# A change to a kernel

A Trainium2 kernel in Tile. Each change is traced through the code before it is run; then its result is given, and at the end why.

## The inputs

From the reference program:

~~~python
D_MODEL = 2048
BATCH = 1
SEQ = 256
DEPTH = 2
GRID_W = 64
EPS = 1e-6
ROPE_THETA = 10000.0
MIX_HALF = D_MODEL // 2
GLA_DV = 128
GLA_DK = GLA_DV // 2
GLA_HEADS = MIX_HALF // GLA_DV
GLA_LOWRANK = 16
GLA_TAU = 16.0
GLA_CHUNK = 64
NA_DH = 128
NA_HEADS = MIX_HALF // NA_DH
NA_KH = 8
NA_KW = 16
SSD_INNER = MIX_HALF
SSD_HEADDIM = 64
SSD_HEADS = SSD_INNER // SSD_HEADDIM
SSD_GROUPS = 2
SSD_STATE = 128
SSD_CONV = 5
SSD_CHUNK = 128
SSD_CONV_DIM = SSD_INNER + 2 * SSD_GROUPS * SSD_STATE
SWA_DH = 128
SWA_HEADS = MIX_HALF // SWA_DH
SWA_KV_HEADS = SWA_HEADS // 4
SWA_WINDOW = 128
SWA_BLOCK = 128
FFN_HIDDEN = -(-8 * D_MODEL // (3 * 256)) * 256
N_EVEN = (DEPTH + 1) // 2
N_ODD = DEPTH // 2
EVEN_SPLITS = (GLA_HEADS * GLA_DK, GLA_HEADS * GLA_DK, GLA_HEADS * GLA_DV, GLA_HEADS * GLA_DV,
               2 * GLA_LOWRANK, NA_HEADS * NA_DH, NA_HEADS * NA_DH, NA_HEADS * NA_DH)
EVEN_IN = sum(EVEN_SPLITS)
EVEN_MIX = GLA_HEADS * GLA_DV + NA_HEADS * NA_DH
def setup_inputs(seed: int = 0) -> dict:
    key = jax.random.key(seed)
    ks = jax.random.split(key, 24)
    f32 = jnp.float32
    def nrm(k, shape, scale):
        return jax.random.normal(k, shape, f32) * scale
    ne, no = N_EVEN, N_ODD
    dt0 = jnp.exp(jax.random.uniform(ks[17], (no, 2, SSD_HEADS), f32,
                                     minval=math.log(1e-3), maxval=math.log(1e-1)))
    return {
        'x': nrm(ks[0], (BATCH, SEQ, D_MODEL), 1.0),
        'norm_gains': 1.0 + nrm(ks[1], (DEPTH, 4, D_MODEL), 0.05),
        'ffn_w_gate': nrm(ks[2], (DEPTH, D_MODEL, FFN_HIDDEN), D_MODEL ** -0.5),
        'ffn_w_up': nrm(ks[3], (DEPTH, D_MODEL, FFN_HIDDEN), D_MODEL ** -0.5),
        'ffn_w_down': nrm(ks[4], (DEPTH, FFN_HIDDEN, D_MODEL), FFN_HIDDEN ** -0.5),
        'even_w_in': nrm(ks[5], (ne, D_MODEL, EVEN_IN), D_MODEL ** -0.5),
        'even_w_out': nrm(ks[6], (ne, EVEN_MIX, D_MODEL), EVEN_MIX ** -0.5),
        'gla_w_decay': nrm(ks[7], (ne, 2, GLA_LOWRANK, GLA_HEADS * GLA_DK), GLA_LOWRANK ** -0.5),
        'gla_b_decay': nrm(ks[8], (ne, 2, GLA_HEADS * GLA_DK), 0.1),
        'gla_norm': 1.0 + nrm(ks[9], (ne, GLA_HEADS * GLA_DV), 0.05),
        'na_rpb': nrm(ks[10], (ne, NA_HEADS, 2 * NA_KH - 1, 2 * NA_KW - 1), 0.1),
        'odd_w_in': nrm(ks[11], (no, D_MODEL, ODD_IN), D_MODEL ** -0.5),
        'odd_w_out': nrm(ks[12], (no, ODD_MIX, D_MODEL), ODD_MIX ** -0.5),
        'ssd_conv_w': nrm(ks[13], (no, SSD_CONV, SSD_CONV_DIM), SSD_CONV ** -0.5),
        'ssd_conv_b': nrm(ks[14], (no, SSD_CONV_DIM), 0.02),
        'ssd_dt_bias': dt0 + jnp.log(-jnp.expm1(-dt0)),
        'ssd_a_log': jnp.log(jax.random.uniform(ks[15], (no, 2, SSD_HEADS), f32, minval=1.0, maxval=16.0)),
        'ssd_d': 1.0 + nrm(ks[16], (no, SSD_HEADS), 0.1),
        'ssd_norm': 1.0 + nrm(ks[18], (no, SSD_INNER), 0.05),
        'swa_sink': nrm(ks[19], (no, SWA_HEADS), 0.5),
    }
def setup_inputs(seed=0):
    import zlib
    import numpy as np
    out = dict(_drawn_inputs(seed))
    spreads = {}
    factors = {'ssd_conv_b': 3.598, 'swa_sink': 29.378}
    for name, (base, spread) in spreads.items():
        noise = np.random.default_rng([zlib.crc32(name.encode()), seed]).standard_normal(out[name].shape)
        drawn = base * np.exp(spread * noise) if base else spread * noise
        out[name] = __import__('jax').numpy.asarray(drawn.astype(out[name].dtype))
    for name, factor in factors.items():
        out[name] = (out[name] * factor).astype(out[name].dtype)
    return out
~~~

## The kernel

This version passes the check below. Parts that the changes do not touch are left out, as marked.

~~~python
from collections import deque
import numpy as np
import concourse.bass as bass
import concourse.tile as tile
from concourse import mybir
F32 = mybir.dt.float32
F32R = mybir.dt.float32r
U8 = mybir.dt.uint8
AF = mybir.ActivationFunctionType
ALU = mybir.AluOpType
AX = mybir.AxisListType
PSUM = bass.MemoryType.PSUM
P = 128
D = 2048
T = 256
HID = 5632
EPS = 1e-6
NEG = -1.0e30
GRID = 64
CH = 2048
NBLK = HID // 512
PAIRS = [(0, 1), (2, 3), (4, 5), (6, 7), (8, 9)]
LONE = 10
LVLS = (64, 32, 16, 8, 4, 2, 1)
RPW = 64
PREP = 200
TLSIM = True
NORM = 400
RATE0, WIDTH0 = 1.0, 5
RATE1, WIDTH1 = .9, 6
NCHUNK = 298
NQUAD = 80
AHEAD, SETTLE = 2, 4
LAG = 2
PSTT, PADD, PY, AY = (1, 2), True, True, 1
SY = 2
XMODE, MULP = ("ddpd", "daaa", "dadd"), True
PROG = ("X0 X1 p p X2 q X3 T0 q G0 T1 q G1 q T2 L0 p L1 x1 T3 x2 x3 G2 p p L2 G3 x0 p L3",
        "", "t0 t1 g0 l0 g1 t2 l1 g2 t3 l2 g3 l3")
START = ("T0 T1 G0 G1 L0 p L1", "t0", "g0 t1 l0 g1 l1", "p", "T2 T3 G2 G3 L2 t2 L3 t3", "g2 l2 g3 l3")
CONST_PARTS = {
    "ca": (("ident", (128,)), ("gT", (4, 16))),
    "cb": (("wdec", (512,)), ("bdec", (2, 4)), ("gnT", (8,)), ("nawin", (64,))),
    "cc": (("swm", (2, 256)), ("ropet", (2, 2, 128))),
    "cd": (("tri", (2, 128)), ("convw", (12, 5)), ("convb", (12,)), ("dtb", (1,)),
           ("alog", (1,)), ("dskip", (16,)), ("sink", (8,)), ("snT", (8,))),
}
def constants():
    i = np.arange(P)
    lv = np.zeros((P, len(LVLS) + 1, P), np.float32)
    for j, h in enumerate(LVLS):
        blk, half = i // (2 * h), (i // h) % 2
        lv[:, j] = (blk[:, None] == blk[None, :]) & (half[:, None] != half[None, :])
    lv[:, len(LVLS)] = np.eye(P, dtype=np.float32)
    c = np.arange(GRID)
    st = np.clip(c - 8, 0, GRID - 16)
    inside = (c[None, :] >= st[:, None]) & (c[None, :] < st[:, None] + 16)
    nawin = np.where(np.tile(inside, (2, 1))[::-1], 0.0, NEG).astype(np.float32)
# ... lines 59 to 61 left out
    half = 64
# ... lines 63 to 72 left out
class Trunk:
    def __init__(self, tc, dr, out, stage=99):
        self.tc, self.nc, self.dr, self.out, self.stage = tc, tc.nc, dr, out, stage
        self.plan = []
        self.pending = deque()
        self.bg = []
        self.early = deque()
        self.hooks, self.mid = deque(), deque()
        self.lag = 2 * LAG
        self.nraw = 0
        self.rate, self.width, self.credit = 1.0, 3, 0.0
        self.n = 0
        self.pinned = {}
        self.pinning = ()
        self.ready = deque()
        self.tight = False
        self.splan, self.sraw, self.squeue = [], {}, deque()
    def nm(self, s):
        self.n += 1
        return f"{s}_{self.n}"
    def slot(self, shape, dt=F32, nm="s4"):
        return self.s4.tile(shape, dt, tag="s4", name=self.nm(nm))
    def tmp(self, shape, dt=F32, nm="t2"):
        return self.t2.tile(shape, dt, tag="t2", name=self.nm(nm))
    def mtmp(self, shape, dt=F32, nm="t2m"):
        return self.t2m.tile(shape, dt, tag="t2m", name=self.nm(nm))
    def small(self, shape, nm="sm", tag="sm"):
        return self.smp.tile(shape, F32, tag=tag, name=self.nm(nm))
    def mx(self, shape=(P, 512), nm="mx"):
        return self.pmx.tile(list(shape), F32, tag="mx", name=self.nm(nm))
    def spawn(self, gen):
        self.bg.append(gen)
    def step(self):
        for g in self.bg[:self.width]:
            if next(g, self) is self:
                self.bg.remove(g)
    def tick(self, n=1.0):
        self.credit += n * self.rate
        while self.credit >= 1.0:
            self.credit -= 1.0
            self.step()
    def until(self, cond):
        while not cond():
            self.step()
    def load_half(self):
        c = slice(self.nraw % 2 * 1024, self.nraw % 2 * 1024 + 1024)
        with self.tc.high_priority():
            raw = self.raw.tile([P, 1024], F32, tag="raw", name=self.nm("raw"))
            self.tc.keep_in_program_order(
                self.nc.sync.dma_start(out=raw, in_=self.dr["wstream"][self.nraw // 2][:, c]))
        self.nraw += 1
        self.early.append(raw)
    def chunk(self, kind, name, idx, k0, n0):
        if self.hooks and len(self.plan) == self.hooks[0][0]:
            self.hooks.popleft()[1]()
        self.plan.append((kind, name, idx, k0, n0))
        while len(self.ready) < 2:
            self.prep()
        n = 2 if kind == "A" else 8
        return [tuple(v.rearrange("p (k n) -> p k n", k=n) for v in self.ready.popleft()) for _ in range(2)]
    def prep(self):
        while len(self.early) < 4 and self.nraw < 2 * NCHUNK:
            self.load_half()
        if not self.early:
            return
        self.ready.append(self.halves(self.early.popleft()))
    def halves(self, src):
        nc = self.nc
        with self.tc.high_priority(offset=PREP):
            hi = self.whi.tile([P, 1024], F32R, tag="whi", name=self.nm("whi"))
            self.pin(nc.scalar.copy(hi, src))
            lo = self.wlo.tile([P, 1024], F32R, tag="wlo", name=self.nm("wlo"))
            self.pin(nc.vector.tensor_sub(lo, src, hi.bitcast(F32)))
        return hi, lo
    def push(self, *f):
        self.pending.extend(f)
        while len(self.pending) > self.lag:
            self.pending.popleft()()
    def flush(self):
        while self.pending:
            self.pending.popleft()()
    def unit_a(self, chunks, xk, evac):
        nc = self.nc
        last = len(chunks) - 1
        ps = {}
        def part(t, ci, w, kt0, half):
            if ci == 0 and half == 0:
                ps[t] = self.pacc.tile([P, 512], F32, tag="acc", name=self.nm("acc"))
            for k in (2 * half, 2 * half + 1):
                wh, wl = w[half]
                xh, xl = xk(kt0 + k, t)
                s, e = ci == 0 and k == 0, ci == last and k == 3
                self.pin(nc.tensor.matmul(ps[t], xh, wh[:, k % 2], start=s, stop=False))
                self.pin(nc.tensor.matmul(ps[t], xh, wl[:, k % 2], start=False, stop=False))
                self.pin(nc.tensor.matmul(ps[t], xl, wh[:, k % 2], start=False, stop=e))
            if ci == last and half:
                evac(t, ps[t])
            self.tick(0.5)
        if self.tight:
            self.flush()
        for ci, (name, idx, k0, n0, kt0) in enumerate(chunks):
            w = self.chunk("A", name, idx, k0, n0)
            if self.tight:
                for half in range(2):
                    part(0, ci, w, kt0, half)
                    part(1, ci, w, kt0, half)
                continue
            for half in range(2):
                part(0, ci, w, kt0, half)
                if self.mid:
                    self.mid.popleft()()
            self.push(*(lambda h=h, ci=ci, w=w, kt0=kt0: part(1, ci, w, kt0, h) for h in range(2)))
    def unit_b(self, name, idx, n0, xt, kind="B"):
        nc = self.nc
        self.flush()
        w = self.chunk(kind, name, idx, 0, n0)
        ps = self.pacc.tile([P, T], F32, tag="acc", name=self.nm("accb"))
        for kt in range(16):
            wh, wl = w[kt // 8]
            xh, xl = xt[0][kt // 4][:, kt % 4, :], xt[1][kt // 4][:, kt % 4, :]
            nc.tensor.matmul(ps, wh[:, kt % 8], xh, start=kt == 0, stop=False)
            nc.tensor.matmul(ps, wh[:, kt % 8], xl, start=False, stop=False)
            nc.tensor.matmul(ps, wl[:, kt % 8], xh, start=False, stop=kt == 15)
            if kt % 8 == 7:
                self.tick()
        return ps
    def new_xt(self, n=4, nm="xt"):
        return ([self.slot([P, 4, T], F32R, nm + "h") for _ in range(n)],
                [self.slot([P, 4, T], F32R, nm + "l") for _ in range(n)])
    @staticmethod
    def xk(xt):
        def f(kt, t):
            sl = slice(t * P, (t + 1) * P)
            return xt[0][kt // 4][:, kt % 4, sl], xt[1][kt // 4][:, kt % 4, sl]
        return f
    def split(self, ps, hi, lo, gcol=None, tmp=None):
        nc = self.nc
        if gcol is not None:
            t = (tmp or self.tmp)([P, 4, P], nm="gx")
            nc.vector.tensor_tensor(out=t, in0=ps, in1=gcol.unsqueeze(2).broadcast_to([P, 4, P]), op=ALU.mult)
            ps = t
        nc.scalar.copy(hi, ps)
        nc.vector.tensor_sub(lo, ps, hi.bitcast(F32))
    def pin(self, ins):
        eng = ins.ins.engine
        if str(eng).split(".")[-1] in self.pinning:
            if eng in self.pinned:
                self.tc.add_manual_dep(ins.ins, self.pinned[eng], mybir.DependencyInfo(
                    mybir.DependencyClass.NoSync, mybir.DependencyReason.DATA), reason="order")
            self.pinned[eng] = ins.ins.name
        return ins
    def transpose4(self, src):
        ps = self.mx([P, 4, P], "tp")
        for j in range(4):
            self.pin(self.nc.tensor.transpose(ps[:, j, :], src[:, j * P:(j + 1) * P], self.ident))
        return ps
    def rstd(self, ssp, n, dim, out, eps=EPS):
        nc = self.nc
        if n > 1:
            s = self.small([P, 1], "ss")
            nc.vector.reduce_sum(out=s, in_=ssp, axis=AX.X)
        else:
            s = ssp
        m = self.small([P, 1], "ms")
        nc.vector.tensor_scalar(out=m, in0=s, scalar1=1.0 / dim, scalar2=eps, op0=ALU.mult, op1=ALU.add)
        nc.gpsimd.tensor_tensor(out=out, in0=m, in1=self.mhalf, op=ALU.pow)
    def sumsq(self, src, acc):
        j = self.junk.tile([P, 512], mybir.dt.bfloat16, tag="junk", name=self.nm("sq"))
        self.nc.scalar.activation(j, src, AF.Square, accum_out=acc)
    def begin_norm(self, li, gi):
        nc = self.nc
        xt = ([None] * 4, [None] * 4)
        rs = [None, None]
        ssp = [None, None]
        gain = self.gT[:, li * 2 + gi // 2]
        def piece(t, j, src):
            if xt[0][j] is None:
                xt[0][j], xt[1][j] = self.slot([P, 4, T], F32R, "xth"), self.slot([P, 4, T], F32R, "xtl")
            if j == 0:
                ssp[t] = self.small([P, 4], "nss", "nss")
                rs[t] = self.keep.tile([P, 1], F32, tag="nrs", bufs=4, name=self.nm("nrs"))
            sl = slice(t * P, (t + 1) * P)
            hi, lo = xt[0][j][:, :, sl], xt[1][j][:, :, sl]
            with self.tc.high_priority(offset=NORM):
                ps = self.transpose4(src)
            yield
            with self.tc.high_priority(offset=NORM):
                gx = self.tmp([P, 4, P], nm="gx")
                self.pin(nc.vector.tensor_tensor(out=gx, in0=ps, in1=gain[:, 4 * j:4 * j + 4].unsqueeze(2)
                                                 .broadcast_to([P, 4, P]), op=ALU.mult))
                self.pin(nc.scalar.copy(hi, gx))
            yield
            with self.tc.high_priority(offset=NORM):
                self.pin(nc.vector.tensor_sub(lo, gx, hi.bitcast(F32)))
            self.sumsq(src, ssp[t][:, j:j + 1])
            if j == 3:
                self.rstd(ssp[t], 4, D, rs[t])
        return xt, rs, piece
    def rstd_rows(self, rs):
        nc = self.nc
        row = self.keep.tile([P, T], F32, tag="rstdB", bufs=1, name=self.nm("rstdB"))
        ps = self.mx([P, T], "rb")
        for t in range(2):
            dg = self.tmp([P, P], nm="dg")
            nc.vector.tensor_scalar(out=dg, in0=self.ident, scalar1=rs[t], scalar2=None, op0=ALU.mult)
            nc.tensor.matmul(ps[:, t * P:(t + 1) * P], self.ones[:, 0:P], dg, start=True, stop=True)
        nc.vector.tensor_copy(row, ps)
        return row
    def post(self, li, gi, nseg, after, f=None):
        nc = self.nc
# ... lines 283 to 288 left out
        def seg(mk, xk):
# ... lines 290 to 292 left out
            if last:
# ... lines 294 to 297 left out
                for n in range(4):
                    gb[n] = self.mtmp([P, 512], nm="gb")
                    self.tc.keep_in_program_order(nc.gpsimd.dma_start(
                        out=gb[n], in_=self.dr["norm_gains"][li, gi, n * 512:(n + 1) * 512].partition_broadcast(P)))
            def add(t, ps, n, pin=False):
                if f[t][n // 2] is None:
                    f[t][n // 2] = self.slot([P, 1024], nm="f")
                d = f[t][n // 2][:, (n % 2) * 512:(n % 2) * 512 + 512]
                if si == 0 and not given:
                    nc.scalar.copy(d, ps)
                else:
                    i = nc.vector.tensor_add(d, d, ps)
                    if pin:
                        self.pin(i)
                return d
            live = {}
            def run(prog):
                for c in prog.split():
                    if c == "p":
                        self.prep()
                        continue
                    if c == "q":
                        self.pending.popleft()()
                        continue
                    t, j = int(c[0].islower()), int(c[1])
                    if c[0] not in "Xx":
                        if live[t, j] is not None:
                            next(live[t, j], None)
                        continue
                    s2 = slice((j % 2) * 512, (j % 2) * 512 + 512)
                    xs, d = self.x[t][j // 2][:, s2], f[t][j // 2][:, s2]
                    with self.tc.high_priority(offset=NORM):
                        mode = XMODE[2 if li == 1 and gi == 3 and t else t][j]
                        if mode != "d":
                            if mode == "a":
                                nc.scalar.mul(d, d, rs[t])
                            else:
                                nc.gpsimd.tensor_scalar(out=d, in0=d, scalar1=rs[t], scalar2=None, op0=ALU.mult)
                            nc.gpsimd.tensor_add(out=xs, in0=xs, in1=d)
                        else:
                            self.pin(nc.vector.scalar_tensor_tensor(out=xs, in0=d, scalar=rs[t], in1=xs,
                                                                    op0=ALU.mult, op1=ALU.add))
                        live[t, j] = after(t, j, xs)
# ... lines 341 to 367 left out
                def end():
                    run(PROG[2])
                    self.pinning = ()
# ... lines 371 to 374 left out
        xt, rs, _ = norm
        xk = self.xk(xt)
        def gate_up(b, take):
            sg = {}
            def ev_gate(t, ps):
                sg[t] = self.tmp([P, 512], nm="sg")
                nc.scalar.activation(sg[t], ps, AF.Silu, scale=rs[t])
            def ev_up(t, ps):
                h = self.tmp([P, 512], nm="h")
                nc.vector.scalar_tensor_tensor(out=h, in0=ps, scalar=rs[t], in1=sg[t], op0=ALU.mult, op1=ALU.mult)
                take(t, self.transpose4(h))
            self.unit_a([("ffn_w_gate", li, 512 * c, 512 * b, 4 * c) for c in range(4)], xk, ev_gate)
            self.unit_a([("ffn_w_up", li, 512 * c, 512 * b, 4 * c) for c in range(4)], xk, ev_up)
# ... lines 388 to 394 left out
            def keep(t, tp, b):
                h[t, b] = self.mtmp([P, 4, P], nm="hT")
                nc.scalar.copy(h[t, b], tp)
# ... lines 398 to 408 left out
        def whole(t, tp):
            sl = slice(t * P, (t + 1) * P)
            self.split(tp, ht[0][0][:, :, sl], ht[1][0][:, :, sl])
# ... lines 412 to 424 left out
        self.tight = False
        seg = self.post(li, 3, 1, after, f[:2])
        seg(lambda n: [("ffn_w_down", li, 512 * LONE, 512 * n, 0)], self.xk(ht))
    def sload(self):
        if not self.squeue:
            return
        li, b, n = self.squeue.popleft()
        with self.tc.high_priority():
            tiles = [self.slot([P, 1024], nm="sw") for _ in range(2)]
            for i, r in enumerate(tiles):
                self.tc.keep_in_program_order(self.nc.sync.dma_start(
                    out=r, in_=self.dr["sstream"][len(self.splan)][:, i * 1024:(i + 1) * 1024]))
        self.splan.append(("A", "ffn_w_down", li, 512 * b, 512 * n))
        self.sraw[li, b, n] = tiles
    def combos(self, h):
        nc = self.nc
        out = {}
        def put(key, src):
            o = self.slot([P, 2, 4, P], F32R, "so")
            nc.scalar.copy(o[:, 0], src)
            nc.vector.tensor_sub(o[:, 1], src, o[:, 0].bitcast(F32))
            out[key] = o
# ... lines 447 to 462 left out
    def quads(self, li, pair, ops, f, first):
# ... lines 464 to 466 left out
        for p in range(2):
            n0, n1 = 2 * p, 2 * p + 1
            raw = {}
            def add(dst, src):
                with self.tc.high_priority(offset=PREP):
                    for a, b in zip(dst, src):
                        nc.vector.tensor_add(a, a, b)
            def r(b, n):
                return self.sraw[li, pair[b], n]
            def form(key):
                if key == "t1":
                    add(r(0, n0), r(0, n1))
                if key == "t2":
                    add(r(0, n0), r(1, n1))
                    add(r(0, n1), r(1, n1))
                if key == "t4":
                    add(r(0, n0), r(1, n0))
                return {"b11": r(0, n0), "t1": r(0, n0), "t2": r(0, n0), "b22": r(1, n1) if key == "b22" else None,
                        "t3": r(0, n1), "b21": r(1, n0) if key == "b21" else None, "t4": r(0, n0)}[key]
            order = ("b11", "t1", "t2", "b22", "t3", "b21", "t4")
            ready = deque()
            def prep():
                for key in order:
                    w = form(key)
                    for i in range(2):
                        ready.append(self.halves(w[i]))
                        if i == 1 and key in ("b22", "t3", "t4"):
                            self.sload()
                        if key == "t4" and i == 0:
                            self.sload()
                        yield
            ahead = prep()
            def c(t, n):
                return f[t][n // 2][:, (n % 2) * 512:(n % 2) * 512 + 512]
            u = f[2][:, p * 512:p * 512 + 512]
            into = {"b11": ((c(0, n0), 1, True), (u, 1, True)), "t1": ((c(0, n1), 1, True), (c(1, n1), 1, True)),
                    "t2": ((u, 1, False),), "b22": ((c(0, n1), 1, False),),
                    "t3": ((c(1, n0), 1, True), (c(1, n1), -1, False)),
                    "b21": ((c(0, n0), 1, False),), "t4": ((c(1, n0), 1, False),)}
            for _ in range(AHEAD):
                next(ahead, None)
            for key in order:
                ps = self.mx([P, 512], "sq")
                x = ops[key]
                for i in range(2):
                    next(ahead, None)
                    wh, wl = (v.rearrange("p (k n) -> p k n", k=2) for v in ready.popleft())
                    for k in range(2):
                        s, e = i == 0 and k == 0, i == 1 and k == 1
                        xh, xl = x[:, 0, 2 * i + k], x[:, 1, 2 * i + k]
                        nc.tensor.matmul(ps, xh, wh[:, k], start=s, stop=False)
                        nc.tensor.matmul(ps, xh, wl[:, k], start=False, stop=False)
                        nc.tensor.matmul(ps, xl, wh[:, k], start=False, stop=e)
                    if i == 0:
                        yield
                for d, sign, new in into[key]:
                    if first and new:
                        nc.scalar.copy(d, ps)
                    else:
                        (nc.vector.tensor_add if sign > 0 else nc.vector.tensor_sub)(d, d, ps)
                yield
    def load_x(self, t, j, eng):
        self.x[t][j] = self.slot([P, 1024], nm="x")
        with self.tc.high_priority():
            self.tc.keep_in_program_order(eng.dma_start(
                out=self.x[t][j], in_=self.xsrc[t][:, j * 1024:(j + 1) * 1024]))
    def load_const(self, key, eng):
        parts = CONST_PARTS[key]
        n = sum(int(np.prod(p[1])) for p in parts)
        k = self.const.tile([P, n], F32, name=key) if key == "ca" else self.slot([P, n], nm=key)
        self.tc.keep_in_program_order(eng.dma_start(out=k, in_=self.dr[key]))
        c = 0
        for name, shape in parts:
            n = int(np.prod(shape))
            v = k[:, c:c + n]
            c += n
            if len(shape) == 2:
                v = v.rearrange("p (a b) -> p a b", a=shape[0])
            elif len(shape) == 3:
                v = v.rearrange("p (a b c) -> p a b c", a=shape[0], b=shape[1])
            setattr(self, name, v)
    def setup(self, ctx):
        nc, tc, dr = self.nc, self.tc, self.dr
        pool = lambda name, bufs, **k: ctx.enter_context(tc.tile_pool(name=name, bufs=bufs, **k))
        self.const = pool("const", 1)
        self.keep = pool("keep", 2)
        self.smp = pool("small", 8)
        self.raw = pool("raw", 5)
        self.whi = pool("whi", 7)
        self.wlo = pool("wlo", 7)
        self.s4 = pool("s4", 26)
        self.t2 = pool("t2", 4)
        self.t2m = pool("t2m", 6)
        self.junk = pool("junk", 1)
        self.pacc = pool("pacc", 4, space=PSUM)
        self.pmx = pool("pmx", 4, space=PSUM)
        self.dram = pool("dram", 1, space=bass.MemoryType.DRAM)
        self.xsrc = [self.dr["x"][t * P:(t + 1) * P] for t in range(2)]
        self.mhalf = self.const.tile([P, 1], F32, name="mhalf")
        nc.gpsimd.memset(self.mhalf, -0.5)
        self.load_const("ca", nc.scalar)
        self.x = [[None, None], [None, None]]
        self.load_x(0, 0, nc.sync)
        self.load_half()
        self.load_half()
        self.load_x(1, 0, nc.sync)
# ... lines 573 to 576 left out
        self.ones = self.const.tile([P, T], F32, name="ones")
        nc.vector.memset(self.ones, 1.0)
    def mul_row(self, out, ps, row, c=None):
        nc = self.nc
        if c is None:
            nc.vector.tensor_mul(out, ps, row)
        else:
            nc.vector.scalar_tensor_tensor(out=out, in0=ps, scalar=c, in1=row, op0=ALU.mult, op1=ALU.mult)
    def nat_unit(self, name, n0, key, silu2=False):
        rs, nc = self.in_rs, self.nc
        dst = []
        def evac(t, ps):
            if t == 0:
                dst.append(self.slot([P, 2, 512], nm=key))
            o = dst[0][:, t]
            nc.scalar.activation(o, ps, AF.Copy, scale=rs[t])
            if silu2:
                th = self.tmp([P, 512], nm="th")
                nc.scalar.activation(th, o, AF.Tanh, scale=0.5)
                nc.vector.scalar_tensor_tensor(out=o, in0=th, scalar=1.0, in1=o, op0=ALU.add, op1=ALU.mult)
            if t == 1:
                self.have[key] = dst[0]
        self.unit_a([(name, 0, 512 * c, n0, 4 * c) for c in range(4)], self.xk(self.in_xt), evac)
    def need(self, *keys):
        while any(k not in self.have for k in keys):
            yield
    def out_seg(self, seg, name, mix, ks, keys):
        self.until(lambda: all(k in self.have for k in keys))
        seg(lambda n: [(name, 0, 512 * q, 512 * n, 4 * q) for q in ks], self.xk(mix))
    def new_mix(self, mix, s):
        mix[0][s], mix[1][s] = self.slot([P, 4, T], F32R, "mixh"), self.slot([P, 4, T], F32R, "mixl")
        return mix[0][s], mix[1][s]
    def even_mixers(self, norm, after):
        nc = self.nc
        self.have = {}
        self.in_xt, self.in_rs, _ = norm
        xt, w = self.in_xt, "even_w_in"
        mix = ([None] * 4, [None] * 4)
        self.rate, self.width = RATE0, WIDTH0
        self.nat_unit(w, 2048, "sg0", True)
        self.flush()
        self.load_const("cb", nc.gpsimd)
        self.restart = self.slot([P, 512], nm="restart")
        nc.gpsimd.memset(self.restart, 1.0)
        nc.gpsimd.memset(self.restart.rearrange("p (a b) -> p a b", a=4)[:, :, 0:1], 0.0)
        lv = self.slot([P, len(LVLS) + 1, P], nm="lvf")
        nc.gpsimd.dma_start(out=lv, in_=self.dr["lv"])
        self.lv = self.slot([P, len(LVLS) + 1, P], U8, nm="lv")
        nc.vector.tensor_copy(self.lv, lv)
        row = self.rstd_rows(self.in_rs)
        lrT = self.keep.tile([48, T], F32, tag="lrT", bufs=1, name="lrT")
        ps = self.unit_b(w, 0, 3072, xt, "L")
        nc.vector.tensor_mul(lrT, ps[0:48], row[0:48])
        for half in range(2):
            self.spawn(self.gla(half, lrT, mix))
        for half in range(2):
            t = self.slot([P, 2, 2, T], nm="gqk")
            for j in range(2):
                c0 = (2 * half + j) * P
                self.mul_row(t[:, 1, j], self.unit_b(w, 0, 512 + c0, xt), row)
                self.mul_row(t[:, 0, j], self.unit_b(w, 0, c0, xt), row, 0.125)
            self.have[f"qk{half}"] = t
        self.nat_unit(w, 1024, "gv0")
        self.nat_unit(w, 1024 + 512, "gv1")
        self.nat_unit(w, 2048 + 512, "sg1", True)
        for u in range(2):
            nq, nk = self.slot([P, 4, T], nm="nq"), self.slot([P, 4, T], nm="nk")
            for h in range(4):
                c0 = (4 * u + h) * P
                back = lambda x: x.rearrange("p (a t) -> p a t", a=2)[:, :, ::-1]
                self.mul_row(nq[:, h].rearrange("p (a t) -> p a t", a=2), back(self.unit_b(w, 0, 3104 + c0, xt)),
                             back(row), P ** -0.5)
                self.mul_row(nk[:, h], self.unit_b(w, 0, 4128 + c0, xt), row)
            self.nat_unit(w, 5152 + 512 * u, f"nv{u}")
            self.flush()
            self.new_mix(mix, 2 + u)
            for h in range(4):
                self.spawn(self.na_head(u, h, nq, nk, mix))
        seg = self.post(0, 1, 3, after)
        self.out_seg(seg, "even_w_out", mix, (0, 1), ("gla0", "gla1"))
        self.out_seg(seg, "even_w_out", mix, (2,), [f"na{h}" for h in range(4)])
        self.out_seg(seg, "even_w_out", mix, (3,), [f"na{h}" for h in range(4, 8)])
    def gla(self, half, lrT, mix):
        b = yield from self.gla_decay(half, lrT)
        yield from self.need(f"qk{half}")
        at, cr = yield from self.gla_attn(half, self.have[f"qk{half}"], b)
        yield from self.need(f"gv{half}", f"sg{half}")
        yield from self.gla_out(half, at, cr, self.have[f"gv{half}"], self.have[f"sg{half}"], mix)
        self.have[f"gla{half}"] = True
    def gla_decay(self, half, lrT):
        nc = self.nc
        m = self.slot([P, 2, 512], nm="gm")
        a = self.slot([P, 2, 512], nm="ga")
        for d in range(2):
            ps = self.mx([P, 2, T], "gz")
            for j in range(2):
                hp = 2 * half + j
                r = slice(32 * d, 32 * d + 16)
                nc.tensor.matmul(ps[:, j], self.wdec[r, hp * P:(hp + 1) * P], lrT[r], start=True, stop=True)
                b = self.bdec[:, d, hp:hp + 1]
                nc.scalar.activation(a[:, d, j * T:(j + 1) * T], ps[:, j], AF.Abs, bias=b)
# ... lines 678 to 689 left out
    def gla_scores(self, e):
        nc = self.nc
        res = []
        for i in range(2):
            ps = self.mx([P, 2, 2, P], "gs")
            r = slice(64 * i, 64 * i + 64)
            for tt in range(2):
                for j in range(2):
                    c = j * T + tt * P
                    nc.tensor.matmul(ps[:, tt, j], e[r, 1, c:c + P], e[r, 0, c:c + P], start=True, stop=True)
            res.append(ps)
        return res
    def gla_attn(self, half, qk, b):
# ... lines 703 to 705 left out
        for li, h in enumerate(LVLS):
# ... lines 707 to 711 left out
            ek = e[:, 1].rearrange("p (n o h) -> p n o h", n=n, o=2)
            fr = f[:, :, 0, h - 1:h].broadcast_to([P, n, h])
            wr = w[:, :, 1, 0:1].broadcast_to([P, n, h])
            nc.vector.tensor_sub(eq[:, :, 1], f[:, :, 1], fr)
# ... lines 716 to 731 left out
        for i, ps in enumerate(self.gla_scores(e)):
# ... lines 733 to 755 left out
    def gla_out(self, half, at, cr, gv, sg, mix):
        nc = self.nc
        mh, ml = self.new_mix(mix, half)
        for tt in range(2):
# ... lines 760 to 781 left out
            yield
    def na_head(self, u, h, nq, nk, mix):
        nc = self.nc
        b = self.mtmp([P, 6, GRID], nm="nb")
        rp = self.dr["rpb"][4 * u + h]
        src = bass.AP(tensor=rp.tensor, offset=rp.offset + 5 * RPW + 16 + 15 - (P - 1),
                      ap=[[1, P], [RPW, 6], [1, GRID]])
# ... lines 789 to 796 left out
    def swa_head(self, u, h, mix):
        hd = 4 * u + h
        yield from self.need("kT", "wv", f"qT{u}")
        qT, kT, wv = (self.have[k] for k in (f"qT{u}", "kT", "wv"))
        yield from self.attend(qT[:, h], kT[:, u], lambda kt: wv[:, kt, u * P:(u + 1) * P],
                               lambda qt: self.swm[:, qt], self.sink[:, hd:hd + 1],
                               mix[0][2 + u][:, h], mix[1][2 + u][:, h])
        self.have[f"swa{hd}"] = True
    def attend(self, qT, kT, v, bias, sink, oh, ol, rev=False):
        nc = self.nc
        ps = self.mx([P, 2, T], "as")
        sc = self.mtmp([P, 2, T], nm="sc")
        mxv = self.small([P, 2], "mxv", "mxv")
        nm = self.small([P, 2], "nmx", "mxv")
# ... lines 811 to 832 left out
        pt = self.mx([P, 2, T], "apt")
        for kt in range(2):
            for qt in range(2):
                nc.tensor.transpose(pt[:, kt, qt * P:(qt + 1) * P], sc[:, qt, kt * P:(kt + 1) * P], self.ident)
        pT = self.mtmp([P, 2, T], nm="pT")
        if rev:
            nc.scalar.copy(pT.rearrange("p a (b t) -> p (a b) t", b=2),
                           pt.rearrange("p a (b t) -> p (a b) t", b=2)[:, :, ::-1])
        else:
            nc.scalar.copy(pT, pt)
        yield
        po = self.mx([P, T], "apo")
        for kt in range(2):
            nc.tensor.matmul(po, v(kt), pT[:, kt], start=kt == 0, stop=kt == 1)
        nc.scalar.copy(oh, po)
        nc.vector.tensor_sub(ol, po, oh.bitcast(F32))
        yield
    def rope(self, q, nh, t, dst, scale, key):
        nc = self.nc
        cos = self.ropet[:, 0, t].rearrange("p (b c) -> p b c", b=2).unsqueeze(1).broadcast_to([P, nh, 2, 64])
        sin = self.ropet[:, 1, t].rearrange("p (b c) -> p b c", b=2).unsqueeze(1).broadcast_to([P, nh, 2, 64])
        u = self.mtmp([P, nh, 2, 64], nm="ru")
        nc.vector.tensor_mul(u, q[:, :, ::-1, :], sin)
        nc.vector.tensor_mul(q, q, cos)
# ... lines 857 to 860 left out
        for h in range(nh):
            nc.tensor.transpose(tp[:, h], qf[:, h], self.ident)
        nc.scalar.mul(dst[:, :, t * P:(t + 1) * P], tp, scale)
        if t == 1:
            self.have[key] = dst
        yield
    def odd_mixers(self, norm, after):
        nc = self.nc
        self.have = {}
        self.in_xt, self.in_rs, _ = norm
        xt, rs, w = self.in_xt, self.in_rs, "odd_w_in"
        mix = ([None] * 4, [None] * 4)
        xk = self.xk(xt)
        self.rate, self.width = RATE1, WIDTH1
        self.load_const("cc", nc.gpsimd)
        self.load_const("cd", nc.gpsimd)
        kw = []
        def ev_kv(t, ps):
            if t == 0:
                kw.append(self.slot([P, 4, T], nm="kw"))
            q = self.mtmp([P, 2, 2, 64], nm="rq")
            nc.scalar.activation(q.rearrange("p a b c -> p (a b c)"), ps[:, 0:256], AF.Copy, scale=rs[t])
            nc.scalar.activation(kw[0][:, 2 + t], ps[:, 256:512], AF.Copy, scale=rs[t])
            self.spawn(self.rope(q, 2, t, kw[0][:, 0:2], 1.0, "kT"))
            if t == 1:
                self.have["wv"] = kw[0][:, 2:4]
        self.unit_a([(w, 0, 512 * c, 3616, 4 * c) for c in range(4)], xk, ev_kv)
        self.flush()
        row = self.rstd_rows(rs)
        ps = self.unit_b(w, 0, 2560, xt, "L")
        self.spawn(self.ssd_dt(ps, row))
        ssp = [self.small([P, 2], "yss", "yss") for _ in range(2)]
        for g in range(2):
            bc = self.mtmp([P, 2, T], nm="bc")
            for i in range(2):
                self.conv(8 + 2 * i + g, xt, row, self.conv_end(bc[:, i], f"bc{g}{i}"))
            self.spawn(self.ssd(g, bc, ssp))
            xs = self.slot([P, 2, 512], nm="xs")
            self.have[f"xs{g}"] = xs
            for c in range(4):
                self.conv(4 * g + c, xt, row, self.conv_end_x(xs, c, f"xs{g}{c}"))
        for u in range(2):
            qT = []
            def ev_q(t, ps, u=u, qT=qT):
                if t == 0:
                    qT.append(self.slot([P, 4, T], nm="qT"))
                q = self.mtmp([P, 4, 2, 64], nm="rq")
                nc.scalar.activation(q.rearrange("p a b c -> p (a b c)"), ps, AF.Copy, scale=rs[t])
                self.spawn(self.rope(q, 4, t, qT[0], P ** -0.5, f"qT{u}"))
            self.unit_a([(w, 0, 512 * c, 2592 + 512 * u, 4 * c) for c in range(4)], xk, ev_q)
            self.flush()
            self.new_mix(mix, 2 + u)
            for h in range(4):
                self.spawn(self.swa_head(u, h, mix))
        self.nat_unit(w, 0, "sz0", True)
        self.nat_unit(w, 512, "sz1", True)
        self.flush()
        self.spawn(self.ssd_out(ssp, mix))
        seg = self.post(1, 1, 3, after)
        self.out_seg(seg, "odd_w_out", mix, (2,), [f"swa{h}" for h in range(4)])
        self.out_seg(seg, "odd_w_out", mix, (3,), [f"swa{h}" for h in range(4, 8)])
        self.out_seg(seg, "odd_w_out", mix, (0, 1), ("ssd",))
    def conv(self, c, xt, row, end):
        nc = self.nc
        ps = self.unit_b("odd_w_in", 0, 1024 + c * P, xt)
        xp = self.mtmp([P, T + 4], nm="xp")
        nc.gpsimd.memset(xp[:, 0:2], 0.0)
        nc.gpsimd.memset(xp[:, T + 2:T + 4], 0.0)
        nc.vector.tensor_mul(xp[:, 2:T + 2], ps, row)
        def rest():
            y = self.mtmp([P, 2, T], nm="cy")
            nc.scalar.activation(y[:, 0], xp[:, 0:T], AF.Identity, scale=self.convw[:, c, 0:1], bias=self.convb[:, c:c + 1])
            for k in range(1, 5):
                nc.vector.scalar_tensor_tensor(out=y[:, 0], in0=xp[:, k:k + T], scalar=self.convw[:, c, k:k + 1],
                                               in1=y[:, 0], op0=ALU.mult, op1=ALU.add)
            nc.scalar.activation(y[:, 1], y[:, 0], AF.Tanh, scale=0.5)
            yield
            yield from end(y)
        self.spawn(rest())
    def conv_end(self, dst, key):
        def end(y):
            self.nc.vector.scalar_tensor_tensor(out=dst, in0=y[:, 1], scalar=1.0, in1=y[:, 0], op0=ALU.add, op1=ALU.mult)
            self.have[key] = True
            yield
        return end
    def conv_end_x(self, xs, c, key):
        nc = self.nc
        def end(y):
            nc.vector.scalar_tensor_tensor(out=y[:, 1], in0=y[:, 1], scalar=1.0, in1=y[:, 0], op0=ALU.add, op1=ALU.mult)
            ps = self.mx([P, 2, P], "xsT")
            for t in range(2):
                nc.tensor.transpose(ps[:, t], y[:, 1, t * P:(t + 1) * P], self.ident)
            nc.scalar.mul(xs[:, :, c * P:(c + 1) * P], ps, 0.5)
            self.have[key] = True
            yield
        return end
    def ssd_dt(self, ps, row):
        nc = self.nc
        R = 48
        def tl(nm):
            return self.mtmp([R, 2, T], nm=nm)
        xu = tl("dx")
        x, u = xu[:, 0], xu[:, 1]
        nc.vector.tensor_mul(x, ps[0:R], row[0:R])
        nc.scalar.activation(u, x, AF.Abs, bias=self.dtb[0:R])
        dt = self.keep.tile([R, T], F32, tag="lrT", bufs=1, name="dtk")
        nc.vector.tensor_scalar(out=dt, in0=x, scalar1=self.dtb[0:R], scalar2=0.0, op0=ALU.add, op1=ALU.max)
        nc.scalar.activation(u, u, AF.Exp, scale=-1.0)
        ss2 = tl("ds")
        s, s2 = ss2[:, 0], ss2[:, 1]
        nc.vector.tensor_scalar_add(s, u, 2.0)
        nc.vector.reciprocal(s, s)
        yield
        nc.vector.tensor_mul(s, s, u)
        nc.vector.tensor_mul(s2, s, s)
        q = x
        nc.vector.tensor_scalar_mul(q, s2, 1.0 / 15.0)
        for k in (13, 11, 9, 7, 5, 3):
            nc.vector.scalar_tensor_tensor(out=q, in0=q, scalar=1.0 / k, in1=s2, op0=ALU.add, op1=ALU.mult)
        yield
        nc.vector.scalar_tensor_tensor(out=q, in0=q, scalar=1.0, in1=s, op0=ALU.add, op1=ALU.mult)
        nc.vector.scalar_tensor_tensor(out=dt, in0=q, scalar=2.0, in1=dt, op0=ALU.mult, op1=ALU.add)
        ea = self.small([R, 1], "ea")
        nc.scalar.activation(ea, self.alog[0:R], AF.Exp)
        da = u
        nc.vector.tensor_scalar(out=da, in0=dt, scalar1=ea, scalar2=-1.0, op0=ALU.mult, op1=ALU.mult)
        ac = self.slot([R, T], nm="ack")
        one = self.ones
        nc.vector.tensor_tensor_scan(ac[0:32], one[0:32], da[0:32], 0.0, ALU.mult, ALU.add)
        nc.vector.tensor_tensor_scan(ac[32:48][:, ::-1], one[32:48], da[32:48][:, ::-1], 0.0, ALU.mult, ALU.add)
        yield
        hl = self.slot([R, 2, T], F32R, nm="achl")
        nc.scalar.copy(hl[:, 0], ac)
        nc.vector.tensor_sub(hl[:, 1], ac, hl[:, 0].bitcast(F32))
        tp = self.mx([P, 4, R], "dtT")
        for t in range(2):
            sl = slice(t * P, (t + 1) * P)
            nc.tensor.transpose(tp[:, t], ac[:, sl], self.ident[0:R, 0:R])
            nc.tensor.transpose(tp[:, 2 + t], dt[:, sl], self.ident[0:R, 0:R])
        nat = self.slot([P, 4, R], nm="dtn")
        nc.vector.tensor_copy(nat, tp)
        sel = self.keep.tile([R, R], F32R, tag="sel", bufs=1, name="sel")
        nc.scalar.copy(sel, self.ident[0:R, 0:R])
        self.have["dt"] = (hl, nat, sel)
        yield
    def ssd_cb(self, bc):
        nc = self.nc
        ps = self.mx([P, 2, T], "cb")
        for mt in range(2):
            nc.tensor.matmul(ps[:, mt], bc[:, 0, mt * P:(mt + 1) * P], bc[:, 1], start=True, stop=True)
        x = self.slot([P, 6, P], nm="cbx")
        l0, l1 = slice(0, P), slice(P, T)
# ... lines 1013 to 1103 left out
    def run(self, ctx):
        nc = self.nc
        self.setup(ctx)
        norm = self.begin_norm(0, 0)
        live = {}
        def run(prog):
            for c in prog.split():
                if c == "p":
                    self.prep()
                    continue
                t, j = int(c[0].islower()), int(c[1])
                if (t, j) not in live:
                    live[t, j] = norm[2](t, j, self.x[t][j // 2][:, (j % 2) * 512:(j % 2) * 512 + 512])
                next(live[t, j], None)
        run(START[0])
        self.lag = 0
        self.mid.extend(lambda p=p: run(p) for p in START[1:])
        def full():
            self.lag = 2 * LAG
        self.hooks.append((4, full))
        def last(t, j, xs):
            nc.sync.dma_start(out=self.out[t * P:(t + 1) * P, j * 512:(j + 1) * 512], in_=xs)
        def saved(name, piece):
            keep = [self.dram.tile([P, D], F32, name=f"{name}{t}") for t in range(2)]
            def take(t, j, xs):
                nc.gpsimd.dma_start(out=keep[t][:, j * 512:(j + 1) * 512], in_=xs)
                self.xsrc[t] = keep[t]
                return piece(t, j, xs)
            return take
        for li in range(2):
            mid = self.begin_norm(li, 2)
            end = self.stage == 2 * li + 1
            (self.even_mixers, self.odd_mixers)[li](norm, last if end else saved(f"xm{li}", mid[2]))
            if end:
                return
            end = self.stage == 2 * li + 2 or li == 1
            norm = None if end else self.begin_norm(1, 0)
            self.ffn(li, mid, last if end else saved(f"xf{li}", norm[2]))
            if end:
                return
def tile_trunk(tc, dr, out, stage=99):
    from contextlib import ExitStack
    with ExitStack() as ctx:
        k = Trunk(tc, dr, out, stage)
        k.run(ctx)
        k.flush()
    return k.plan, k.splan
def pack_chunk(kind, w, k0, n0):
    if kind == "A":
        return w[k0:k0 + 512, n0:n0 + 512].reshape(4, P, 512).transpose(1, 0, 2).reshape(P, CH)
    if kind == "B":
        return w[:, n0:n0 + P].reshape(16, P, P).transpose(1, 0, 2).reshape(P, CH)
    z = np.zeros((16, P, P), w.dtype)
    z[:, :, 0:16] = w[:, n0:n0 + 16].reshape(16, P, 16)
    z[:, :, 32:48] = w[:, n0 + 16:n0 + 32].reshape(16, P, 16)
    return z.transpose(1, 0, 2).reshape(P, CH)
# ... lines 1160 to 1176 left out
    for nm, src in (("dtb", "ssd_dt_bias"), ("alog", "ssd_a_log")):
# ... lines 1178 to 1187 left out
BIG = ("ffn_w_gate", "ffn_w_up", "ffn_w_down", "even_w_in", "even_w_out", "odd_w_in", "odd_w_out")
def build(small, stage=99):
    import concourse.bacc as bacc
    nc = bacc.Bacc("TRN2", target_bir_lowering=False, num_devices=1)
    dr = {k: nc.dram_tensor(k, v.shape, mybir.dt.from_np(v.dtype), kind="ExternalInput").ap() for k, v in small.items()}
    dr["sstream"] = nc.dram_tensor("sstream", (NQUAD, P, CH), F32, kind="ExternalInput").ap()
    dr["wstream"] = nc.dram_tensor("wstream", (NCHUNK, P, CH), F32, kind="ExternalInput").ap()
    out = nc.dram_tensor("y", (T, D), F32, kind="ExternalOutput").ap()
    with tile.TileContext(nc, schedule_with_timeline_sim=TLSIM) as tc:
        plan = tile_trunk(tc, dr, out, stage)
    return nc, plan
# ... lines 1199 to 1202 left out
    nc, plan = build(small)
# ... lines 1204 to 1206 left out
        for c, (kind, name, idx, k0, n0) in enumerate(items):
# ... lines 1208 to 1212 left out
~~~

## The check

Each version is built for the chip and then run in the instruction-level simulator with its race detector on. The run must end, and the outputs must be finite and agree with the reference within bounds. A version can fail by a data race, a semaphore race, a deadlock, NaN or inf, wrong values, a read of memory that it has not written, or a refusal by the build. The simulator fills memory that was never written with NaN and refuses most reads of bytes that still belong to an earlier tile. Tile gives a tile its slot at its first write; tiles of one tag take their slots in the order in which the code first writes them, while other ready work may be reordered; a deadlock over slots is found when the kernel is built.

## Change 1, to the kernel above

~~~diff
--- before.py
+++ after.py
@@ -187,12 +187,11 @@
         self.flush()
         w = self.chunk(kind, name, idx, 0, n0)
         ps = self.pacc.tile([P, T], F32, tag="acc", name=self.nm("accb"))
+        both = ps.unsqueeze(1).broadcast_to([P, 2, T])
         for kt in range(16):
             wh, wl = w[kt // 8]
-            xh, xl = xt[0][kt // 4][:, kt % 4, :], xt[1][kt // 4][:, kt % 4, :]
-            nc.tensor.matmul(ps, wh[:, kt % 8], xh, start=kt == 0, stop=False)
-            nc.tensor.matmul(ps, wh[:, kt % 8], xl, start=False, stop=False)
-            nc.tensor.matmul(ps, wl[:, kt % 8], xh, start=False, stop=kt == 15)
+            nc.tensor.matmul(ps, wl[:, kt % 8], xt[0][kt // 4][:, kt % 4, :], start=kt == 0, stop=False)
+            nc.tensor.matmul(both, wh[:, kt % 8], xt[2][kt // 4][:, :, kt % 4, :], start=False, stop=kt == 15)
             if kt % 8 == 7:
                 self.tick()
         return ps
@@ -241,13 +240,14 @@
         self.nc.scalar.activation(j, src, AF.Square, accum_out=acc)
     def begin_norm(self, li, gi):
         nc = self.nc
-        xt = ([None] * 4, [None] * 4)
+        xt = ([None] * 4, [None] * 4, [None] * 4)
         rs = [None, None]
         ssp = [None, None]
         gain = self.gT[:, li * 2 + gi // 2]
         def piece(t, j, src):
             if xt[0][j] is None:
-                xt[0][j], xt[1][j] = self.slot([P, 4, T], F32R, "xth"), self.slot([P, 4, T], F32R, "xtl")
+                xt[2][j] = self.s8.tile([P, 2, 4, T], F32R, tag="s8", name=self.nm("xt"))
+                xt[0][j], xt[1][j] = xt[2][j][:, 0], xt[2][j][:, 1]
             if j == 0:
                 ssp[t] = self.small([P, 4], "nss", "nss")
                 rs[t] = self.keep.tile([P, 1], F32, tag="nrs", bufs=4, name=self.nm("nrs"))
@@ -554,7 +554,8 @@
         self.raw = pool("raw", 5)
         self.whi = pool("whi", 7)
         self.wlo = pool("wlo", 7)
-        self.s4 = pool("s4", 26)
+        self.s4 = pool("s4", 18)
+        self.s8 = pool("s8", 4)
         self.t2 = pool("t2", 4)
         self.t2m = pool("t2m", 6)
         self.junk = pool("junk", 1)
~~~

### Trace

1. The diff, hunk by hunk.
 - `unit_b`: adds `both = ps.unsqueeze(1).broadcast_to([P, 2, T])`, a view of the `acc` tile. Three matmuls per `kt` become two: `wl` times hi into `ps`, then `wh` times `xt[2][kt // 4][:, :, kt % 4, :]` into `both`.
 - `begin_norm`: `xt` gains a third list. Hi and lo become views `[:, 0]` and `[:, 1]` of one `[P, 2, 4, T]` tile, tag `s8`.
 - `setup`: `s4` falls from 26 to 18 buffers, and pool `s8` gets 4.

2. Space. An `s4` slot is 4*256*4 = 4096 bytes. An `s8` slot is 2*4*256*4 = 8192 bytes. Before: 26*4096 = 106496. After: 18*4096 + 4*8192 = 73728 + 32768 = 106496. The sum is unchanged, so this change adds no bytes.

3. Who writes the bytes of `xt[2]`? `piece` takes `hi, lo = xt[0][j][:, :, sl], xt[1][j][:, :, sl]`. Then `nc.scalar.copy(hi, gx)` and `nc.vector.tensor_sub(lo, gx, hi.bitcast(F32))` fill them. For t=0 they fill columns 0..127, for t=1 columns 128..255. Over j=0..3 every index 4j..4j+3 of both planes is written. A read through `xt[2][j]` names bytes of both planes, so it depends on both planes' writers. In the even mixer the first `unit_b` comes after `self.nat_unit(w, 2048, "sg0", True)` and `self.flush()`, so all pieces stand earlier in program order.

4. Shapes at kt=0: `xt[2][0][:, :, 0, :]` is [128, 2, 256]. The plane step is 1024 elements, the inner step 1, and 512 columns in all. At kt=7 it is `xt[2][1][:, :, 3, :]`, and at kt=15 `xt[2][3][:, :, 3, :]`. The stationary `wh[:, kt % 8]` is [128, 128]. The 512 moving columns meet the limit of 512. The output names 512 positions over 256 fp32 words, all inside one 2 KiB bank. The views stay F32R and the producers are the same as before, so the dtypes match.

5. Does every caller of `unit_b` supply a third list? Calls pass `xt` from `self.in_xt` in `even_mixers` and `odd_mixers`, also through `conv`. `run` makes that norm with `begin_norm(0, 0)` or `begin_norm(1, 0)`. `new_xt` and `mix` keep two lists, and the printed matmul reads of those go through `self.xk`, which reads only indices 0 and 1. `begin_norm` returns `xt, rs, piece`, so the unpackings keep three parts. No missing index is printed.

6. Accumulation flags. At kt=0 the `wl` matmul has start=True and covers all 256 columns, so it clears the bits of the bank and overwrites with wl*hi. The next matmul has start=False. Its first 256 outputs meet set bits and add wh*hi, and its second 256 outputs land on the same words and should add wh*lo. At kt=15 `stop=kt == 15` now sits on the second matmul, the last of the group. All three products remain: wl*hi, wh*hi, wh*lo.

7. Does one matmul that names a word twice add both outputs? The Trainium skill (PSUM page) states the flag 0x0 rule per output element: a set bit means the current output element is accumulated onto the destination. The streaming account on the TensorE page says columns enter one per cycle. The two visits to a word are 256 columns apart. Read element by element, the word receives both sums. A model that gathers old values once and scatters the sums would keep only wh*lo, an enormous error. The Trainium skill measures no repeated PSUM output. The repeat warning belongs to DMA destinations, which have a different read-modify-write path. The stated element rule supports the addition, though the question keeps a real residue.

8. Is the step-0 output legal? Dim 0 keeps the partition step, and the later dim steps 0 elements along the partition, which the AP encoding can hold. The PSUM cacheline remark on non-contiguous patterns concerns speed. The inner run of 256 is contiguous. No stated operand rule is broken.

9. `s8` rotation. The tiles of `begin_norm(0, 0)` take 4 slots. The next 4, for `mid`, are first written in `piece` during the last segment of `post`. By then all reads of `in_xt` stand earlier in program order, in `unit_b` and `nat_unit`. The readers of the old tiles need no later `s8` tile, so slot 1 is released before the fifth tile needs it. `mid` is read by `gate_up`, and `begin_norm(1, 0)` writes after the down projection starts to finish. The same holds for the odd layer.

10. `s4` with 18. While an `xt` is live, the old pool left 26 - 8 = 18 slots for everything else, which is the new number. The difference arises after `xt` dies. In the even `post` the tiles are f 4, mix 8, and at seg 0 possibly nq, nk and nv for two u, which is 6, plus `cb` 1: 19. That exceeds 18 by one. Does it lock? `na_head` and `attend` as printed use `mtmp`, `small` and `mx`, with no later `s4` tile, so heads 0..3 can finish and release three slots. The first writes of f may be late but not impossible. At the last segment, f 4, x 4, mix at most 8 and `cb` 1 give 17.

11. Odd `post`: f 4, mix 2 and 3 take 4, `cc` and `cd` 2, `kw` 1, `qT` 1, sz 2, xs 2, `dtn` 1 give 17 before tiles of the left-out `ssd` and `ssd_out`. The swa heads release `cc`, `kw` and `qT` without new `s4` tiles. The order of the SSD tiles is left out, so this count cannot be finished, and no cycle follows from printed lines.

12. FFN: f 5, seven `so` operands and `sw` pairs ran beside a live `xt` before. That phase has the same 18. After `xt` dies, the printed needs are f, x and `ht`, about 4 + 4 + 2 = 10. `combos` and `ffn` are partly left out. The old bound covers the heavy part.

13. Weighing. The riskiest new access is the write through `both`. It rests on the per-element accumulate rule and on the preceding start matmul that sets all 256 columns. A tool that applies the repeat only once would give wrong values. Second comes the smaller `s4` in the odd tail, a possible deadlock with unseen terms. Neither is shown to fail by printed lines, so the forecast is a narrow pass.

Verdict before the run: it passes the check (chance of passing: 56 in 100).

### Result

The version was refused by the build.

~~~text
AssertionError: Matmult output 0 (accb_87_410): the access pattern [[256, 128], [0, 2], [1, 256]] ([step, count] pairs, steps in elements) names some elements more than once. No semaphore wait can go between two writes of one instruction, and bass does not define which of them stays (an accumulating DMA loses additions). Name each element once, or split the instruction into several, each waiting for the one before to complete.
  line 1149, in tile_trunk: k.run(ctx)
  line 1137, in run: (self.even_mixers, self.odd_mixers)[li](norm, last if end else saved(f"xm{li}", mid[2]))
  line 629, in even_mixers: ps = self.unit_b(w, 0, 3072, xt, "L")
  line 194, in unit_b: nc.tensor.matmul(both, wh[:, kt % 8], xt[2][kt // 4][:, :, kt % 4, :], start=False, stop=kt == 15)
~~~

## Trying a fix

The build refuses the output `both` of tile `accb_87_410`. In [[256, 128], [0, 2], [1, 256]], the pair [0, 2] comes from `broadcast_to([P, 2, T])` on `ps`, so 512 output positions name only 256 words, each twice. Step 7 raised the doubt but relied on per-element accumulation; step 8 wrongly judged the pattern legal. The traceback reaches it at the first `unit_b` call, `"L"`, on the added `matmul(both, ...)`. No other printed output is broadcast.

A repair that keeps two matmuls per `kt` needs 512 distinct words and one later sum of their halves. A `[P, 2, T]` tile takes 2*256*4 = 2048 bytes, exactly the bank already reserved by `acc`. Summing inside `unit_b` leaves every caller a `[P, T]` result. Vector takes only one PSUM tensor input, so one half first passes through SBUF.

~~~diff
--- before.py
+++ after.py
@@ -187,13 +187,18 @@
         self.flush()
         w = self.chunk(kind, name, idx, 0, n0)
-        ps = self.pacc.tile([P, T], F32, tag="acc", name=self.nm("accb"))
-        both = ps.unsqueeze(1).broadcast_to([P, 2, T])
+        ps = self.pacc.tile([P, 2, T], F32, tag="acc", name=self.nm("accb"))
         for kt in range(16):
             wh, wl = w[kt // 8]
-            nc.tensor.matmul(ps, wl[:, kt % 8], xt[0][kt // 4][:, kt % 4, :], start=kt == 0, stop=False)
-            nc.tensor.matmul(both, wh[:, kt % 8], xt[2][kt // 4][:, :, kt % 4, :], start=False, stop=kt == 15)
+            if kt == 0:
+                nc.tensor.matmul(ps, wh[:, kt % 8], xt[2][kt // 4][:, :, kt % 4, :], start=True, stop=False)
+            nc.tensor.matmul(ps[:, 0], wl[:, kt % 8], xt[0][kt // 4][:, kt % 4, :], start=False, stop=False)
+            if kt > 0:
+                nc.tensor.matmul(ps, wh[:, kt % 8], xt[2][kt // 4][:, :, kt % 4, :], start=False, stop=kt == 15)
             if kt % 8 == 7:
                 self.tick()
-        return ps
+        part = self.tmp([P, T], nm="part")
+        nc.scalar.copy(part, ps[:, 1])
+        nc.vector.tensor_add(ps[:, 0], ps[:, 0], part)
+        return ps[:, 0]
     def new_xt(self, n=4, nm="xt"):
         return ([self.slot([P, 4, T], F32R, nm + "h") for _ in range(n)],
~~~

Every output word is now named once. The 512-column matmul both starts and stops the group, and the sum keeps all three products. The acc bank is unchanged; `part` fits a t2 slot and its only reader follows immediately, so it adds little slot risk. The main remaining risk is the 18-buffer `s4` pool in the odd tail, where left-out SSD tiles could expose a slot deadlock. That keeps a pass only moderately likely. Chance of passing: 62 in 100.

The patched version passed the check.

The passing run confirms that a `[P, 2, T]` output with distinct words is accepted and that its summed halves give correct values. It also shows no slot deadlock with `s4` at 18. The patched version was not run on a chip. The patch cures the fault for the check and keeps two matmuls per `kt`; it gives up having the matmul add wh*lo onto the words of the other two products. That product is still summed over `kt` in PSUM, in its own half, and a copy and an add per `unit_b` call join the halves.

## Why change 1 failed

The deciding rule comes from the builder's message: one instruction must name each output element once, because no semaphore wait can stand between two of its own writes. Intended accumulation is no exemption. The PSUM rule for set bits, on which the trace leaned, does not license a repeat within one matmul. Before the change the three products went into plain `ps` as separate matmuls, each naming a word once, so the sum was built across instructions.

On a chip. The build refuses this version, so no program exists and nothing reaches a chip.

The trace in hindsight. Step 8 went wrong: "No stated operand rule is broken". It asked only whether the pattern could be encoded and how it met the cachelines, not whether an output may name a word twice. Step 7 had met the right question, then set the repeat rule aside as belonging to "DMA destinations". Step 6's "should add" carried the same assumption. Step 13 carried it into the forecast: it weighed the write through `both` only as a risk of wrong values, not of a refusal by the build. Step 4 had already counted the positions and the words that show the repeat.

The second worry, a slot deadlock from `s4` at 18 (steps 10, 11 and 13), did not come true. The patched version keeps that pool size and the `s8` pool, and it passed. Step 9's account of the `s8` rotation held as well. Step 11's count of 17 was short by at least one printed tile: `ssd_dt` puts `hl`, the `achl` slot of `s4`, into `self.have["dt"]` beside the counted `dtn`.

To carry over. When a change broadcasts or otherwise repeats an instruction's output view, count the positions the pattern names against the distinct elements. If the first number is larger, the builder refuses the instruction, even where accumulation is intended.
